# A change to a kernel

A Trainium2 kernel in Tile. Each change is traced through the code before it is run; then its result is given, and at the end why.

## The inputs

From the reference program:

~~~python
D_MODEL = 1024
BATCH = 1
SEQ = 512
DEPTH = 1
D_FF = 2816
NORM_EPS = 1e-6
SSD_HEAD_DIM = 64
SSD_HEADS = D_MODEL // SSD_HEAD_DIM
SSD_WIDTH = SSD_HEADS * SSD_HEAD_DIM
SSD_GROUPS = 2
SSD_STATE = 128
SSD_CONV = 4
SSD_CHUNK = 128
ATT_QK_DIM = 64
ATT_V_DIM = 2 * ATT_QK_DIM
ATT_HEADS = D_MODEL // ATT_V_DIM
ATT_WIDTH = ATT_HEADS * ATT_V_DIM
ATT_BLOCK = 128
MIX_WIDTH = SSD_WIDTH + ATT_WIDTH
CONV_CH = SSD_WIDTH + 2 * SSD_GROUPS * SSD_STATE
QK_WIDTH = ATT_HEADS * 2 * ATT_QK_DIM
IN_SIZES = (SSD_WIDTH, CONV_CH, SSD_HEADS, QK_WIDTH, QK_WIDTH, ATT_WIDTH)
IN_WIDTH = SSD_WIDTH + CONV_CH + SSD_HEADS + 2 * QK_WIDTH + ATT_WIDTH
kernel_name = "hymba_ssd_diffattn_macaron"
_drawn_inputs = setup_inputs
def setup_inputs(seed: int = 0) -> dict:
    key = jax.random.key(seed)
    ks = jax.random.split(key, 24)
    f32 = jnp.float32
    def nrm(k, shape, scale):
        return jax.random.normal(k, shape, f32) * scale
    def gain(k, shape):
        return 1.0 + 0.02 * jax.random.normal(k, shape, f32)
    dt0 = jnp.exp(jax.random.uniform(ks[9], (DEPTH, SSD_HEADS), f32, math.log(1e-3), math.log(1e-1)))
    dt_bias = dt0 + jnp.log(-jnp.expm1(-dt0))
    return {
        "x": jax.random.normal(ks[0], (BATCH, SEQ, D_MODEL), f32),
        "ffn1_norm_w": gain(ks[1], (DEPTH, D_MODEL)),
        "ffn1_w_gate": nrm(ks[2], (DEPTH, D_MODEL, D_FF), D_MODEL ** -0.5),
        "ffn1_w_up": nrm(ks[3], (DEPTH, D_MODEL, D_FF), D_MODEL ** -0.5),
        "ffn1_w_down": nrm(ks[4], (DEPTH, D_FF, D_MODEL), D_FF ** -0.5),
        "mix_norm_w": gain(ks[5], (DEPTH, D_MODEL)),
        "w_in": nrm(ks[6], (DEPTH, D_MODEL, IN_WIDTH), D_MODEL ** -0.5),
        "conv_w": nrm(ks[7], (DEPTH, SSD_CONV, CONV_CH), SSD_CONV ** -0.5),
        "conv_b": nrm(ks[8], (DEPTH, CONV_CH), 0.02),
        "dt_bias": dt_bias,
        "a_log": jnp.log(jax.random.uniform(ks[10], (DEPTH, SSD_HEADS), f32, 1.0, 16.0)),
        "d_skip": gain(ks[11], (DEPTH, SSD_HEADS)),
        "ssd_norm_w": gain(ks[12], (DEPTH, SSD_WIDTH)),
        "q_norm_w": gain(ks[13], (DEPTH, ATT_QK_DIM)),
        "k_norm_w": gain(ks[14], (DEPTH, ATT_QK_DIM)),
        "lambda_q1": nrm(ks[15], (DEPTH, ATT_QK_DIM), 0.1),
        "lambda_k1": nrm(ks[16], (DEPTH, ATT_QK_DIM), 0.1),
        "lambda_q2": nrm(ks[17], (DEPTH, ATT_QK_DIM), 0.1),
        "lambda_k2": nrm(ks[18], (DEPTH, ATT_QK_DIM), 0.1),
        "attn_subln_w": gain(ks[19], (DEPTH, ATT_V_DIM)),
        "w_out": nrm(ks[20], (DEPTH, MIX_WIDTH, D_MODEL), MIX_WIDTH ** -0.5),
        "ffn2_norm_w": gain(ks[21], (DEPTH, D_MODEL)),
        "ffn2_w_gate": nrm(ks[22], (DEPTH, D_MODEL, D_FF), D_MODEL ** -0.5),
        "ffn2_w_up": nrm(ks[23], (DEPTH, D_MODEL, D_FF), D_MODEL ** -0.5),
        "ffn2_w_down": nrm(jax.random.fold_in(key, 99), (DEPTH, D_FF, D_MODEL), D_FF ** -0.5),
    }
def setup_inputs(seed=0):
    import zlib
    import numpy as np
    out = dict(_drawn_inputs(seed))
    spreads = {}
    factors = {'ffn1_norm_w': 4.838,
     'conv_b': 3.971,
     'd_skip': 6.116,
     'ssd_norm_w': 5.592,
     'q_norm_w': 6.53,
     'k_norm_w': 6.83,
     'lambda_k1': 3.233,
     'lambda_k2': 5.079,
     'attn_subln_w': 6.822,
     'ffn2_norm_w': 8.0}
    for name, (base, spread) in spreads.items():
        noise = np.random.default_rng([zlib.crc32(name.encode()), seed]).standard_normal(out[name].shape)
        drawn = base * np.exp(spread * noise) if base else spread * noise
        out[name] = __import__('jax').numpy.asarray(drawn.astype(out[name].dtype))
    for name, factor in factors.items():
        out[name] = (out[name] * factor).astype(out[name].dtype)
    return out
~~~

## The kernel

This version passes the check below.

~~~python
from contextlib import ExitStack
import concourse.bass as bass
import concourse.tile as tile
from concourse import mybir
from concourse.masks import make_identity
from concourse._compat import with_exitstack
F32 = mybir.dt.float32
F32R = mybir.dt.float32r
BF16 = mybir.dt.bfloat16
I32 = mybir.dt.int32
AF = mybir.ActivationFunctionType
ALU = mybir.AluOpType
AX = mybir.AxisListType.X
PSUM = bass.MemoryType.PSUM
DRAM = bass.MemoryType.DRAM
P = 128
T = 512
NB = T // P
KD = 8
NF = 22
EPS = 1e-6
PARTS = (6, 8, 8)
LAMBDA_INIT = 0.2
C_N1, C_NM, C_N2, C_CW, C_CB, C_SUB = 0, 8, 16, 24, 72, 84
NCOL = 85
R_DTB, R_AL, R_DS, R_SN, R_QW, R_KW, R_LQ1, R_LK1, R_LQ2, R_LK2 = (
    0, 16, 32, 48, 1072, 1136, 1200, 1264, 1328, 1392)
NROW = 1456
@with_exitstack
def hymba_layer(ctx: ExitStack, tc: tile.TileContext, xT, gu1, dn1a, dn1b, wxbc, wdt, wz, wv, wqk,
                wo, gu2, dn2a, dn2b, cols, rows, out):
    nc = tc.nc
    V, S, G, PE = nc.vector, nc.scalar, nc.gpsimd, nc.tensor
    const = ctx.enter_context(tc.tile_pool(name="const", bufs=1))
    wpool = ctx.enter_context(tc.tile_pool(name="wpool", bufs=4))
    dram = ctx.enter_context(tc.tile_pool(name="dram", bufs=1, space=DRAM))
    psA = ctx.enter_context(tc.tile_pool(name="psA", bufs=2, space=PSUM))
    psJ = ctx.enter_context(tc.tile_pool(name="psJ", bufs=2, space=PSUM))
    psM = ctx.enter_context(tc.tile_pool(name="psM", bufs=2, space=PSUM))
    def pA(name):
        return psA.tile([P, 2, T], F32, tag="A", name=name)
    def pM(name, dt=F32):
        return psM.tile([P, T], dt, tag="M", name=name)
    def pJ(name):
        return psJ.tile([P, T], F32, tag="J", name=name)
    pieces = []
    for gu, dns in ((gu1, (dn1a, dn1b)), (gu2, (dn2a, dn2b))):
        lst = []
        f = 0
        for pi, n in enumerate(PARTS):
            for _ in range(n):
                lst += [(gu[f, 0], 1024), (gu[f, 1], 1024)]
                f += 1
            src = dns[0] if pi == 0 else dns[1][pi - 1]
            lst += [(src[d], n * P) for d in range(KD)]
        pieces.append(lst)
    mixp = [(wxbc[t], 1024) for t in (8, 9, 10, 11)]
    mixp += [(wdt, 128)]
    mixp += [(wxbc[t], 1024) for t in range(8)]
    mixp += [(wz[g, i], 1024) for g in range(4) for i in range(2)]
    mixp += [(wv[g, i], 1024) for g in range(4) for i in range(2)]
    mixp += [(wqk[h, i], 1024) for h in range(8) for i in range(2)]
    mixp += [(wo[d, 0], 1024) for d in range(6)] + [(wo[d, 1], 1024) for d in range(6)]
    mixp += [(wo[d, i], 1024) for d in (6, 7) for i in range(2)]
    pieces = pieces[0] + mixp + pieces[1]
    ready = []
    taken = [0]
    def prep(upto):
        while len(ready) < min(upto, len(pieces)):
            i = len(ready)
            src, n = pieces[i]
            raw = wpool.tile([P, 1024], F32, tag="raw", name=f"raw{i}", bufs=3)
            nc.sync.dma_start(raw[:, :n], src)
            hi = wpool.tile([P, 1024], F32R, tag="whi", name=f"whi{i}")
            lo = wpool.tile([P, 1024], F32R, tag="wlo", name=f"wlo{i}")
            S.copy(hi[:, :n], raw[:, :n])
            V.tensor_sub(lo[:, :n], raw[:, :n], hi[:, :n].bitcast(F32))
            ready.append((hi, lo))
    def piece(ahead=2):
        i = taken[0]
        taken[0] += 1
        prep(i + 1 + ahead)
        return ready[i]
    def blk(w, k, width=P):
        return w[:, k * width:(k + 1) * width]
    def mm3(ps, w, k, xh, xl, start, stop):
        hi, lo = blk(w[0], k), blk(w[1], k)
        PE.matmul(ps, lhsT=hi, rhs=xh, start=start, stop=False)
        PE.matmul(ps, lhsT=hi, rhs=xl, start=False, stop=False)
        PE.matmul(ps, lhsT=lo, rhs=xh, start=False, stop=stop)
    xpool_cm = tc.tile_pool(name="x1", bufs=1, side="right")
    xpool = xpool_cm.__enter__()
    x1 = [xpool.tile([P, T], F32, name=f"x1_{d}") for d in range(KD)]
    col = const.tile([P, NCOL], F32, name="col")
    S.dma_start(col, cols)
    for d in range(KD):
        (nc.sync if d % 2 else S).dma_start(x1[d], xT[d])
        if d == 1:
            prep(1)
    prep(3)
    row = const.tile([P, NROW], F32, name="row")
    G.dma_start(row, rows.partition_broadcast(P))
    ident = const.tile([P, P], F32, name="ident")
    make_identity(nc, ident)
    identr = const.tile([P, P], F32R, name="identr")
    V.tensor_copy(identr, ident)
    identb = const.tile([P, P], BF16, name="identb")
    V.tensor_copy(identb, ident)
    ones = const.tile([P, P], F32, name="ones")
    G.memset(ones, 1.0)
    triu = const.tile([P, P], F32, name="triu")
    G.memset(triu, 1.0)
    G.affine_select(triu, triu, pattern=[[1, P]], compare_op=ALU.is_ge, fill=0.0, base=0,
                    channel_multiplier=-1)
    cmask = const.tile([P, P], BF16, name="cmask")
    G.memset(cmask, 0.0)
    G.affine_select(cmask, cmask, pattern=[[-1, P]], compare_op=ALU.is_ge, fill=-1e30, base=0,
                    channel_multiplier=1)
    epst = const.tile([P, 1], F32, name="epst")
    G.memset(epst, EPS)
    xnpool = ctx.enter_context(tc.tile_pool(name="xn", bufs=1))
    tiny = ctx.enter_context(tc.tile_pool(name="tiny", bufs=2))
    def rsqrt(dst, v, shape, tag):
        y = tiny.tile(shape, F32, tag=f"rs_y{tag}", name="rs_y")
        t = tiny.tile(shape, F32, tag=f"rs_t{tag}", name="rs_t")
        ti = t.bitcast(I32)
        V.tensor_scalar(ti, v.bitcast(I32), 1, None, op0=ALU.arith_shift_right)
        V.tensor_scalar(y.bitcast(I32), ti, -1, 0x5F3759DF, op0=ALU.mult, op1=ALU.add)
        for it in range(3):
            V.tensor_mul(t, y, y)
            V.scalar_tensor_tensor(t, t, -0.5, v, op0=ALU.mult, op1=ALU.mult)
            V.scalar_tensor_tensor(dst if it == 2 else y, t, 1.5, y, op0=ALU.add, op1=ALU.mult)
    class Normed:
        def __init__(self, pool, wcol, name):
            self.xh = pool.tile([P, KD, T], F32R, tag="xnh", name=f"xh{name}")
            self.xl = pool.tile([P, KD, T], F32R, tag="xnl", name=f"xl{name}")
            self.wcol, self.name = wcol, name
            self.acc = const.tile([P, T], F32, tag="nacc", name=f"acc{name}")
            self.rbc = const.tile([P, T], F32, tag="rbc", name=f"rbc{name}")
        def add(self, d, x):
            w = col[:, self.wcol + d:self.wcol + d + 1]
            S.activation(self.xh[:, d, :], x, AF.Copy, scale=w)
            V.scalar_tensor_tensor(self.xl[:, d, :], x, w, self.xh[:, d, :].bitcast(F32),
                                   op0=ALU.mult, op1=ALU.subtract)
            if d == 0:
                S.activation(self.acc, x, AF.Square)
            else:
                sq = tiny.tile([P, T], F32, tag="sq", name="sq")
                S.activation(sq, x, AF.Square)
                G.tensor_add(self.acc, self.acc, sq)
        def finish(self):
            ps = pM(f"psr{self.name}")
            for j in range(NB):
                PE.matmul(ps[:, j:j + 1], lhsT=blk(self.acc, j), rhs=ones[:, 0:1], start=True, stop=True)
            self.v = tiny.tile([P, NB], F32, tag="nv", name=f"v{self.name}")
            V.tensor_scalar(self.v, ps[:, :NB], 1.0 / 1024, EPS, op0=ALU.mult, op1=ALU.add)
            self.r = tiny.tile([P, NB], F32, tag="nr", name=f"r{self.name}")
            rsqrt(self.r, self.v, [P, NB], "n")
            dg = tiny.tile([P, NB, P], F32, tag="sq", name="dg")
            pb = pM(f"psb{self.name}")
            for j in range(NB):
                V.tensor_scalar(dg[:, j, :], ident, self.r[:, j:j + 1], None, op0=ALU.mult)
                PE.matmul(blk(pb, j), lhsT=ones, rhs=dg[:, j, :], start=True, stop=True)
            S.copy(self.rbc, pb)
    def ffn(xn, x, done, name):
        with tc.tile_pool(name=f"ffn{name}", bufs=1) as hp, tc.tile_pool(name=f"fft{name}", bufs=2) as tp:
            f = 0
            for pi, n in enumerate(PARTS):
                hh = hp.tile([P, 8, T], F32R, tag="hh", name=f"hh{name}_{pi}")
                hl = hp.tile([P, 8, T], F32R, tag="hl", name=f"hl{name}_{pi}")
                for i in range(n):
                    ps = pA(f"gu{name}_{f}")
                    for g in range(2):
                        w = piece()
                        for k in range(KD):
                            mm3(ps[:, g, :], w, k, xn.xh[:, k, :], xn.xl[:, k, :], k == 0, k == KD - 1)
                    if f == 0:
                        xn.finish()
                    gr = tp.tile([P, T], F32, tag="gr", name="gr")
                    V.tensor_mul(gr, ps[:, 0, :], xn.rbc)
                    S.activation(gr, gr, AF.Silu)
                    ur = tp.tile([P, T], F32, tag="ur", name="ur")
                    V.tensor_mul(ur, ps[:, 1, :], xn.rbc)
                    V.tensor_mul(ur, ur, gr)
                    S.copy(hh[:, i, :], ur)
                    V.tensor_sub(hl[:, i, :], ur, hh[:, i, :].bitcast(F32))
                    f += 1
                for d in range(KD):
                    w = piece()
                    ps = pM(f"dn{name}_{pi}_{d}")
                    for k in range(n):
                        mm3(ps, w, k, hh[:, k, :], hl[:, k, :], k == 0, k == n - 1)
                    V.scalar_tensor_tensor(x[d], ps, 0.5, x[d], op0=ALU.mult, op1=ALU.add)
                    if pi == len(PARTS) - 1:
                        done(d)
    n1 = Normed(xnpool, C_N1, "1")
    for d in range(KD):
        n1.add(d, x1[d])
    xsave = dram.tile([KD, P, T], F32, name="xsave")
    nm = [None]
    def done1(d):
        if d == 0:
            nm[0] = Normed(xnpool, C_NM, "m")
        nm[0].add(d, x1[d])
        G.dma_start(xsave[d], x1[d])
    ffn(n1, x1, done1, "1")
    nm = nm[0]
    xpool_cm.__exit__(None, None, None)
    mix_cm = tc.tile_pool(name="mix", bufs=1)
    mix = mix_cm.__enter__()
    vh = mix.tile([P, NB, 1024], F32R, tag="vh", name="vh")
    vl = mix.tile([P, NB, 1024], F32R, tag="vl", name="vl")
    lam = const.tile([P, 1], F32, name="lam")
    wqk_row = const.tile([P, P], F32, name="wqk_row")
    arow = const.tile([P, 16], F32, name="arow")
    def small_consts():
        pr = tiny.tile([P, 2, 64], F32, tag="lamp", name="lamp")
        V.tensor_mul(pr[:, 0, :], row[:, R_LQ1:R_LQ1 + 64], row[:, R_LK1:R_LK1 + 64])
        V.tensor_mul(pr[:, 1, :], row[:, R_LQ2:R_LQ2 + 64], row[:, R_LK2:R_LK2 + 64])
        sm = tiny.tile([P, 2], F32, tag="lams", name="lams")
        V.tensor_reduce(sm, pr, axis=AX, op=ALU.add)
        S.activation(sm, sm, AF.Exp)
        V.tensor_sub(lam, sm[:, 0:1], sm[:, 1:2])
        V.tensor_scalar(lam, lam, LAMBDA_INIT, None, op0=ALU.add)
        for t in range(2):
            V.scalar_tensor_tensor(wqk_row[:, t * 64:(t + 1) * 64], row[:, R_QW:R_QW + 64], 0.125,
                                   row[:, R_KW:R_KW + 64], op0=ALU.mult, op1=ALU.mult)
        S.activation(arow, row[:, R_AL:R_AL + 16], AF.Exp)
        V.tensor_scalar(arow, arow, -1.0, None, op0=ALU.mult)
    ssd_cm = tc.tile_pool(name="ssd", bufs=1)
    ssd = ssd_cm.__enter__()
    xs = ssd.tile([P, NB, 1024], F32, name="xs")
    sz = ssd.tile([P, NB, 1024], F32, name="sz")
    bT = ssd.tile([P, 2, T], F32, name="bT")
    cT = ssd.tile([P, 2, T], F32, name="cT")
    btok = ssd.tile([P, NB, 2, P], F32, name="btok")
    dts = ssd.tile([P, NB, 16], F32, name="dts")
    acs = ssd.tile([P, NB, 16], F32, name="acs")
    ea = ssd.tile([P, NB, 16], F32, name="ea")
    dsd = ssd.tile([P, NB, 16], F32, name="dsd")
    cdec = ssd.tile([P, NB, 16], F32, name="cdec")
    acs_d = dram.tile([64, P], F32, name="acs_d")
    ysave = dram.tile([NB, 2, P, 4, P], F32, name="ysave")
    cv_cm = tc.tile_pool(name="conv", bufs=2)
    cv = cv_cm.__enter__()
    def conv_tile(t, ps):
        u = cv.tile([P, T + 3], F32, tag="u", name="u")
        G.memset(u[:, 0:3], 0.0)
        V.tensor_mul(u[:, 3:], ps, nm.rbc)
        a = cv.tile([P, T], F32, tag="a", name="a")
        def cw(i):
            c = C_CW + t * 4 + i
            return col[:, c:c + 1]
        V.tensor_scalar(a, u[:, 3:], cw(3), col[:, C_CB + t:C_CB + t + 1], op0=ALU.mult, op1=ALU.add)
        for i in range(3):
            V.scalar_tensor_tensor(a, u[:, i:i + T], cw(i), a, op0=ALU.mult, op1=ALU.add)
        if t >= 8:
            dst = (bT if t < 10 else cT)[:, t % 2, :]
        else:
            dst = cv.tile([P, T], F32, tag="xst", name="xst")
        S.activation(dst, a, AF.Silu)
        return dst
    def conv_tr(t, dst):
        if t < 10:
            pt = pM(f"xt{t}")
            for j in range(NB):
                PE.transpose(blk(pt, j), dst[:, j * P:(j + 1) * P], ident)
            o = xs[:, :, t * P:(t + 1) * P] if t < 8 else btok[:, :, t - 8, :]
            S.copy(o, pt.rearrange("p (a b) -> p a b", a=NB))
    def dt_proj():
        w = piece()
        ps = pM("psdt")
        for k in range(KD):
            hi, lo = blk(w[0], k, 16), blk(w[1], k, 16)
            PE.matmul(ps[:16, :], lhsT=hi, rhs=nm.xh[:, k, :], start=k == 0, stop=False)
            PE.matmul(ps[:16, :], lhsT=hi, rhs=nm.xl[:, k, :], start=False, stop=False)
            PE.matmul(ps[:16, :], lhsT=lo, rhs=nm.xh[:, k, :], start=False, stop=k == KD - 1)
        raw = cv.tile([16, T], F32, tag="dtr", name="dtr", bufs=1)
        S.copy(raw, ps[:16, :])
        pt = pM("psdtT")
        for j in range(NB):
            PE.transpose(pt[:, j * 16:(j + 1) * 16], raw[:, j * P:(j + 1) * P], ident[:16, :16])
        return pt
    def dt_finish(pt):
        sh = [P, NB, 16]
        def tt(name):
            return tiny.tile(sh, F32, tag=name, name=name, bufs=1)
        x = tt("dtx")
        V.tensor_tensor(x, pt[:, :64].rearrange("p (a b) -> p a b", a=NB),
                        nm.r.unsqueeze(2).to_broadcast(sh), op=ALU.mult)
        V.tensor_add(x, x, row[:, R_DTB:R_DTB + 16].unsqueeze(1).to_broadcast(sh))
        u = tt("dtu")
        V.scalar_tensor_tensor(u, x, -1.0, x, op0=ALU.mult, op1=ALU.max)
        S.activation(u, u, AF.Exp, scale=-1.0)
        s = tt("dt_s")
        V.tensor_scalar(s, u, 2.0, None, op0=ALU.add)
        V.reciprocal(s, s)
        V.tensor_mul(s, s, u)
        s2 = tt("dts2")
        V.tensor_mul(s2, s, s)
        p = tt("dtp")
        V.tensor_scalar(p, s2, 2.0 / 15, None, op0=ALU.mult)
        for k in range(6, 0, -1):
            V.scalar_tensor_tensor(p, p, 2.0 / (2 * k + 1), s2, op0=ALU.add, op1=ALU.mult)
        V.scalar_tensor_tensor(p, p, 2.0, s, op0=ALU.add, op1=ALU.mult)
        V.scalar_tensor_tensor(dts, x, 0.0, p, op0=ALU.max, op1=ALU.add)
        da = tt("dta")
        V.tensor_mul(da, dts, arow.unsqueeze(1).to_broadcast(sh))
        da = da.rearrange("p a b -> p (a b)")
        pc = pM("pscs")
        PE.matmul(pc[:, 0:64], lhsT=triu, rhs=da, start=True, stop=True)
        PE.matmul(pc[:, 64:128], lhsT=ones, rhs=da, start=True, stop=True)
        PE.matmul(pc[0:64, 128:256], lhsT=da, rhs=triu, start=True, stop=True)
        flat = lambda z: z.rearrange("p a b -> p (a b)")
        V.tensor_copy(flat(acs), pc[:, 0:64])
        S.activation(flat(ea), flat(acs), AF.Exp)
        V.tensor_sub(flat(dsd), pc[:, 64:128], flat(acs))
        S.activation(flat(dsd), flat(dsd), AF.Exp)
        S.activation(flat(cdec), pc[:, 64:128], AF.Exp)
        at = cv.tile([64, P], F32, tag="acsT", name="acsT", bufs=1)
        V.tensor_copy(at, pc[0:64, 128:256])
        nc.sync.dma_start(acs_d, at)
    order = [(8, 9), (10, 11), (0, 1), (2, 3), (4, 5), (6, 7)]
    pend = []
    for n, pair in enumerate(order):
        if n == 2:
            pt_dt = dt_proj()
            small_consts()
        ps = pA(f"xbc{n}")
        for i in range(2):
            w = piece()
            for k in range(KD):
                mm3(ps[:, i, :], w, k, nm.xh[:, k, :], nm.xl[:, k, :], k == 0, k == KD - 1)
            if n == 0 and i == 0:
                nm.finish()
        if n == 3:
            dt_finish(pt_dt)
        for t, dst in pend:
            conv_tr(t, dst)
        pend = [(t, conv_tile(t, ps[:, i, :])) for i, t in enumerate(pair)]
    last_conv = pend
    hr = const.tile([P, NB], F32, name="hr")
    V.tensor_scalar(hr, nm.r, 0.5, None, op0=ALU.mult)
    e2 = const.tile([P, NB], F32, name="e2")
    V.tensor_scalar(e2, nm.v, EPS, None, op0=ALU.mult)
    def tok_proj(name, cb):
        ws = [piece(), piece()]
        for half in range(2):
            ps = pJ(f"{name}_{half}")
            psv = ps.rearrange("p (b c) -> p b c", c=256)
            for jj in range(2):
                j = half * 2 + jj
                o = psv[:, jj, :]
                for k in range(KD):
                    w = ws[k // 4]
                    hi, lo = blk(w[0], k % 4, 256), blk(w[1], k % 4, 256)
                    xh, xl = nm.xh[:, k, j * P:(j + 1) * P], nm.xl[:, k, j * P:(j + 1) * P]
                    PE.matmul(o, lhsT=xh, rhs=hi, start=k == 0, stop=False)
                    PE.matmul(o, lhsT=xh, rhs=lo, start=False, stop=False)
                    PE.matmul(o, lhsT=xl, rhs=hi, start=False, stop=k == KD - 1)
                if jj == 1:
                    cb(half, psv)
                yield
    state = ssd.tile([P, 2, T], F32, name="state")
    sview = lambda a: a.rearrange("p (a b) -> p a b", b=64)
    def z_group(g):
        def cb(half, ps):
            for jj in range(2):
                j = half * 2 + jj
                zr = sz[:, j, g * 256:(g + 1) * 256]
                th = sb.tile([P, 256], F32, tag="th", name="th")
                S.activation(th, ps[:, jj, :], AF.Tanh, scale=hr[:, j:j + 1])
                S.activation(zr, ps[:, jj, :], AF.Copy, scale=hr[:, j:j + 1])
                V.scalar_tensor_tensor(zr, th, 1.0, zr, op0=ALU.add, op1=ALU.mult)
        return tok_proj(f"z{g}", cb)
    def v_group(g):
        def cb(half, ps):
            for jj in range(2):
                j = half * 2 + jj
                h = vh[:, j, g * 256:(g + 1) * 256]
                S.activation(h, ps[:, jj, :], AF.Copy, scale=nm.r[:, j:j + 1])
                V.scalar_tensor_tensor(vl[:, j, g * 256:(g + 1) * 256], ps[:, jj, :], nm.r[:, j:j + 1],
                                       h.bitcast(F32), op0=ALU.mult, op1=ALU.subtract)
        return tok_proj(f"v{g}", cb)
    def ssd_a(c, g):
        hs = slice(g * 8, g * 8 + 8)
        sh = [P, 8, 64]
        cs = slice(c * P, (c + 1) * P)
        ab = sb.tile([P, 8, P], F32, tag="ab", name="ab", bufs=3)
        nc.sync.dma_start(ab, acs_d[c * 16 + g * 8:c * 16 + g * 8 + 8, :].partition_broadcast(P))
        pcb = pM(f"cb{c}{g}")
        PE.matmul(pcb[:, :P], lhsT=bT[:, g, cs], rhs=cT[:, g, cs], start=True, stop=True)
        cbm = sb.tile([P, P], F32, tag="cbm", name="cbm")
        V.tensor_mul(cbm, pcb[:, :P], triu)
        for h in range(8):
            V.tensor_scalar(ab[:, h, :], ab[:, h, :], acs[:, c, g * 8 + h:g * 8 + h + 1], 0.0,
                            op0=ALU.subtract, op1=ALU.min)
        S.activation(ab, ab, AF.Exp)
        xg = sview(xs[:, c, g * 512:(g + 1) * 512])
        xdt = sb.tile(sh, F32, tag="xdt", name="xdt")
        G.tensor_tensor(xdt, xg, dts[:, c, hs].unsqueeze(2).to_broadcast(sh), op=ALU.mult)
        G.tensor_tensor(ab, ab, cbm.unsqueeze(1).to_broadcast([P, 8, P]), op=ALU.mult)
        xdd = None
        if c < NB - 1:
            xdd = sb.tile(sh, F32, tag="xdd", name="xdd", bufs=1)
            G.tensor_tensor(xdd, xdt, dsd[:, c, hs].unsqueeze(2).to_broadcast(sh), op=ALU.mult)
        y = sb.tile(sh, F32, tag="y", name="y")
        G.tensor_tensor(y, xg, row[:, R_DS + g * 8:R_DS + g * 8 + 8].unsqueeze(2).to_broadcast(sh), op=ALU.mult)
        return ab, xdt, xdd, y
    def ssd_b(c, g, m, xdt, xdd, y):
        hs = slice(g * 8, g * 8 + 8)
        sh = [P, 8, 64]
        cs = slice(c * P, (c + 1) * P)
        pd = pA(f"pd{c}{g}")
        if c > 0:
            PE.matmul(pd[:, 1, :], lhsT=cT[:, g, cs], rhs=state[:, g, :], start=True, stop=True)
            yo = sb.tile(sh, F32, tag="yo", name="yo", bufs=1)
            V.tensor_tensor(yo, sview(pd[:, 1, :]), ea[:, c, hs].unsqueeze(2).to_broadcast(sh), op=ALU.mult)
            G.tensor_add(y, y, yo)
        if c < NB - 1:
            pst = pM(f"st{c}{g}")
            PE.matmul(pst, lhsT=btok[:, c, g, :], rhs=xdd.rearrange("p a b -> p (a b)"), start=True, stop=True)
            st = sview(state[:, g, :])
            if c == 0:
                S.copy(st, sview(pst))
            else:
                V.tensor_tensor(st, st, cdec[:, c, hs].unsqueeze(2).to_broadcast(sh), op=ALU.mult)
                V.tensor_add(st, sview(pst), st)
        for h in range(8):
            PE.matmul(pd[:, 0, h * 64:(h + 1) * 64], lhsT=m[:, h, :], rhs=xdt[:, h, :], start=True, stop=True)
        V.tensor_tensor(y, sview(pd[:, 0, :]), y, op=ALU.add)
        zt = sview(sz[:, c, g * 512:(g + 1) * 512])
        V.tensor_mul(zt, zt, y)
        ss = tiny.tile([P, 1], F32, tag="ss", name=f"ss{c}")
        S.activation(y, zt, AF.Square, accum_out=ss)
        V.tensor_scalar(ss, ss, 1.0 / 512, EPS, op0=ALU.mult, op1=ALU.add)
        rr = tiny.tile([P, 1], F32, tag="ssr", name="ssr")
        rsqrt(rr, ss, [P, 1], "s")
        sl = slice(g * 512, (g + 1) * 512)
        V.scalar_tensor_tensor(sz[:, c, sl], sz[:, c, sl], rr, row[:, R_SN + g * 512:R_SN + (g + 1) * 512],
                               op0=ALU.mult, op1=ALU.mult)
    def ssd_c(c, g):
        yt = sb.tile([P, 4, P], F32, tag="yt", name="yt", bufs=1)
        pt = pM(f"yt{c}{g}")
        for i in range(4):
            PE.transpose(blk(pt, i), sz[:, c, g * 512 + i * P:g * 512 + (i + 1) * P], ident)
        S.copy(yt.rearrange("p a b -> p (a b)"), pt)
        G.dma_start(ysave[c, g], yt)
    steps = [(c, g) for g in range(2) for c in range(NB)]
    plan = [[], [], [0, 1], [2], [3], [4, 5], [6], [7]]
    fills = [z_group(g) for g in range(4)] + [v_group(g) for g in range(4)]
    st_a = {}
    done_c = [0]
    def drain_c(upto):
        while done_c[0] < upto:
            ssd_c(*steps[done_c[0]])
            done_c[0] += 1
    for n, fill in enumerate(fills):
        next(fill)
        if n == 0:
            for t, dst in last_conv:
                conv_tr(t, dst)
            cv_cm.__exit__(None, None, None)
            sb_cm = tc.tile_pool(name="ssdb", bufs=2)
            sb = sb_cm.__enter__()
            next(fill)
            st_a[0] = ssd_a(*steps[0])
            st_a[1] = None
        for s in plan[n]:
            next(fill, None)
            if st_a.get(s + 1) is None and s + 1 < 8:
                st_a[s + 1] = ssd_a(*steps[s + 1])
            ssd_b(*steps[s], *st_a[s])
            drain_c(s)
        for _ in fill:
            pass
    last_ssd = lambda: drain_c(8)
    sub = const.tile([P, 1], F32, name="sub")
    V.tensor_scalar(sub, col[:, C_SUB:C_SUB + 1], 1.0 - LAMBDA_INIT, None, op0=ALU.mult)
    def qk_half(h, half, ps):
        sq = at.tile([P, 2, 256], F32, tag="sq", name="sqk")
        S.activation(sq, ps, AF.Square)
        ss = tiny.tile([P, 2, 4], F32, tag="qss", name="qss")
        V.tensor_reduce(ss, sq.rearrange("p a (b c) -> p a b c", c=64), axis=AX, op=ALU.add)
        V.scalar_tensor_tensor(ss, ss, 1.0 / 64, e2[:, 2 * half:2 * half + 2].unsqueeze(2).to_broadcast([P, 2, 4]),
                               op0=ALU.mult, op1=ALU.add)
        rs = tiny.tile([P, 2, 4], F32, tag="qrs", name="qrs", bufs=6)
        rsqrt(rs, ss, [P, 2, 4], "q")
        qf = at.tile([P, 2, P], F32, tag="qf", name="qf")
        V.tensor_tensor(qf, ps[:, :, 0:P], wqk_row.unsqueeze(1).to_broadcast([P, 2, P]), op=ALU.mult)
        kf = at.tile([P, 2, 2, 64], F32, tag="kf", name="kf")
        V.tensor_tensor(kf, ps[:, :, P:].rearrange("p a (b c) -> p a b c", c=64),
                        rs[:, :, 2:4].unsqueeze(3).to_broadcast([P, 2, 2, 64]), op=ALU.mult)
        qf = qf.rearrange("p a (b c) -> p (a b) c", c=64)
        kf = kf.rearrange("p a b c -> p (a b) c")
        qs = at.tile([P, 4, 2, 64], F32R, tag="qs", name="qs", bufs=2)
        kh = at.tile([P, 4, 2, 64], F32R, tag="kh", name="kh", bufs=2)
        kl = at.tile([P, 4, 2, 64], F32R, tag="kl", name="kl", bufs=2)
        S.copy(qs[:, :, 0, :], qf)
        G.tensor_sub(qs[:, :, 1, :], qf, qs[:, :, 0, :].bitcast(F32))
        kd = kf.unsqueeze(2).to_broadcast([P, 4, 2, 64])
        S.copy(kh, kd)
        G.tensor_tensor(kl, kd, kh.bitcast(F32), op=ALU.subtract)
        qk[h].append((rs, qs, kh, kl))
    qk = {}
    def qk_proj(h):
        qk[h] = []
        return tok_proj(f"qk{h}", lambda half, ps: qk_half(h, half, ps))
    qkT = {}
    def qk_tr(h):
        res = []
        for t in range(2):
            for si, tag in enumerate(("qT", "khT", "klT")):
                pt = pM(f"{tag}{h}{t}", F32R)
                for j in range(NB):
                    s = qk[h][j // 2][1 + si]
                    PE.transpose(blk(pt, j), s[:, (j % 2) * 2 + t].rearrange("p a b -> p (a b)"), identr)
                d = at.tile([P, T], F32R, tag=f"{tag}{t}", name=tag)
                if si == 2:
                    V.tensor_copy(d, pt.bitcast(F32))
                else:
                    S.copy(d, pt.bitcast(F32))
                res.append(d)
        qkT[h] = res
    sm = {}
    def att_s(h, i):
        K = (i + 1) * P
        kc = max(K, 256)
        ps = pA(f"sc{h}{i}")
        for t in range(2):
            qT, khT, klT = qkT[h][3 * t:3 * t + 3]
            PE.matmul(ps[:, t, :kc], lhsT=blk(qT, i), rhs=khT[:, :kc], start=True, stop=False)
            PE.matmul(ps[:, t, :kc], lhsT=blk(qT, i), rhs=klT[:, :kc], start=False, stop=False)
            PE.matmul(ps[:, t, i * P:K], lhsT=identb, rhs=cmask, start=False, stop=True)
        rs = qk[h][i // 2][0][:, i % 2, :]
        nmx = tiny.tile([P, 2], F32, tag="nmx", name="nmx")
        V.tensor_reduce(nmx, ps[:, :, :K], axis=AX, op=ALU.max, negate=True)
        V.tensor_mul(nmx, nmx, rs[:, 0:2])
        pe = at.tile([P, 2, T], F32, tag="pe", name="pe", bufs=2)
        l = tiny.tile([P, 2], F32, tag="l", name="l")
        for t in range(2):
            S.activation(pe[:, t, :K], ps[:, t, :K], AF.Exp, bias=nmx[:, t:t + 1], scale=rs[:, t:t + 1],
                         accum_out=l[:, t:t + 1])
        V.reciprocal(l, l)
        V.scalar_tensor_tensor(l[:, 1:2], l[:, 1:2], -1.0, lam, op0=ALU.mult, op1=ALU.mult)
        V.tensor_scalar(pe[:, 0, :K], pe[:, 0, :K], l[:, 0:1], None, op0=ALU.mult)
        V.scalar_tensor_tensor(pe[:, 0, :K], pe[:, 1, :K], l[:, 1:2], pe[:, 0, :K], op0=ALU.mult, op1=ALU.add)
        sm[i] = pe
    def att_t(h, i):
        K = (i + 1) * P
        pe = sm[i]
        pt = pM(f"at{h}{i}")
        for kb in range(i + 1):
            PE.transpose(blk(pt, kb), pe[:, 0, kb * P:(kb + 1) * P], ident)
        pv = pt[:, :K].rearrange("p (a b) -> p a b", b=P)
        dh = atH[:, 0:i + 1, i * P:(i + 1) * P]
        S.copy(dh, pv)
        V.tensor_tensor(atL[:, 0:i + 1, i * P:(i + 1) * P], pv, dh.bitcast(F32), op=ALU.subtract)
    osqs = {}
    def att_av(h):
        po = pM(f"o{h}")
        for kb in range(NB):
            n0 = min(kb * P, 256)
            st = dict(lhsT=vh[:, kb, h * P:(h + 1) * P])
            PE.matmul(po[:, n0:], rhs=atH[:, kb, n0:], start=kb == 0, stop=False, **st)
            PE.matmul(po[:, n0:], rhs=atL[:, kb, n0:], start=False, stop=False, **st)
            PE.matmul(po[:, n0:], lhsT=vl[:, kb, h * P:(h + 1) * P], rhs=atH[:, kb, n0:], start=False,
                      stop=kb == NB - 1)
        osq = at.tile([P, T], F32, tag="osq", name="osq")
        S.activation(osq, po, AF.Square)
        S.activation(oT[:, h, :], po, AF.Copy, scale=sub[:, 0:1])
        osqs[h] = osq
    def att_n(h):
        osq = osqs[h]
        pm = pM(f"om{h}")
        PE.matmul(pm, lhsT=ones, rhs=osq, start=True, stop=True)
        y0 = osq
        v = at.tile([P, T], F32, tag="ov", name="ov")
        V.tensor_scalar(v, pm, 1.0 / 128, EPS, op0=ALU.mult, op1=ALU.add)
        S.activation(y0, v, AF.Ln)
        S.activation(y0, y0, AF.Exp, scale=-0.5)
        G.tensor_mul(v, v, y0)
        G.tensor_mul(v, v, y0)
        G.tensor_scalar(v, v, -0.5, 1.5, op0=ALU.mult, op1=ALU.add)
        G.tensor_mul(v, v, y0)
        V.tensor_mul(oT[:, h, :], oT[:, h, :], v)
    yhl = []
    def y_split():
        yh = xnpool.tile([P, KD, T], F32R, tag="xnh", name="yh")
        yl = xnpool.tile([P, KD, T], F32R, tag="xnl", name="yl")
        for t in range(KD):
            yt = at.tile([P, T], F32, tag="yt", name="yt", bufs=2)
            nc.sync.dma_start(yt.rearrange("p (a b) -> p a b", a=NB),
                              ysave[:, t // 4, :, t % 4, :].rearrange("a p b -> p a b"))
            S.copy(yh[:, t, :], yt)
            V.tensor_sub(yl[:, t, :], yt, yh[:, t, :].bitcast(F32))
        yhl.extend((yh, yl))
    wo_ps = {}
    def wo_part(d, half):
        w = piece()
        ps = wo_ps[d]
        sh_, sl_ = yhl if half == 0 else ohl
        for k in range(KD):
            mm3(ps, w, k, sh_[:, k, :], sl_[:, k, :], half == 0 and k == 0, half == 1 and k == KD - 1)
            if k == 3:
                yield
        yield
    fillers = []
    def fill():
        while fillers:
            try:
                next(fillers[0])
                return
            except StopIteration:
                fillers.pop(0)
    f0 = qk_proj(0)
    next(f0)
    last_ssd()
    sb_cm.__exit__(None, None, None)
    ssd_cm.__exit__(None, None, None)
    at_cm = tc.tile_pool(name="att", bufs=1)
    at = at_cm.__enter__()
    S.preload_act_table_set("natural_log_exp_and_others")
    oT = at.tile([P, KD, T], F32, tag="oT", name="oT")
    atH = at.tile([P, NB, T], F32R, name="atH")
    atL = at.tile([P, NB, T], F32R, name="atL")
    G.memset(atH[:, 3, 256:384].bitcast(F32), 0.0)
    G.memset(atL[:, 3, 256:384].bitcast(F32), 0.0)
    for _ in f0:
        pass
    fillers += [qk_proj(h) for h in range(1, 8)]
    fill()
    fill()
    for h in range(8):
        if h == 6:
            pass
        qk_tr(h)
        fill()
        if h > 0:
            att_av(h - 1)
        att_s(h, 0)
        att_s(h, 1)
        if h > 0:
            att_n(h - 1)
        fill()
        if h == 6:
            y_split()
            wo_ps[0], wo_ps[1] = pJ("wo0"), pJ("wo1")
            fillers += [wo_part(0, 0), wo_part(1, 0)]
        att_t(h, 0)
        att_s(h, 2)
        att_t(h, 1)
        fill()
        att_s(h, 3)
        att_t(h, 2)
        fill()
        att_t(h, 3)
    att_av(7)
    for d in (2, 4):
        pa = pA(f"wo{d}")
        wo_ps[d], wo_ps[d + 1] = pa[:, 0, :], pa[:, 1, :]
    for d in range(2, 6):
        fillers.append(wo_part(d, 0))
    fill()
    att_n(7)
    ohl = []
    oh = mix.tile([P, KD, T], F32R, tag="vh", name="oh")
    ol = mix.tile([P, KD, T], F32R, tag="vl", name="ol")
    for h in range(8):
        S.copy(oh[:, h, :], oT[:, h, :])
        V.tensor_sub(ol[:, h, :], oT[:, h, :], oh[:, h, :].bitcast(F32))
    ohl.extend((oh, ol))
    at_cm.__exit__(None, None, None)
    x2pool = ctx.enter_context(tc.tile_pool(name="x2", bufs=1, side="right"))
    x2 = [x2pool.tile([P, T], F32, name=f"x2_{d}") for d in range(KD)]
    for d in range(KD):
        G.dma_start(x2[d], xsave[d])
    n2 = Normed(x2pool, C_N2, "2")
    def wo_done(d):
        V.tensor_tensor(x2[d], wo_ps[d], x2[d], op=ALU.add)
        n2.add(d, x2[d])
    while fillers:
        fill()
    for d in range(6):
        for _ in wo_part(d, 1):
            pass
        wo_done(d)
    for d in (6, 7):
        wo_ps[d] = pJ(f"wo{d}")
        for half in range(2):
            for _ in wo_part(d, half):
                pass
        wo_done(d)
    mix_cm.__exit__(None, None, None)
    def done2(d):
        nc.sync.dma_start(out[d], x2[d])
    ffn(n2, x2, done2, "2")
def kernel(**inputs):
    import numpy as np
    import concourse.bacc as bacc
    from concourse.bass_utils import run_bass_kernel_spmd
    a = {k: np.asarray(v) for k, v in inputs.items()}
    def c(v):
        return np.ascontiguousarray(v)
    arrays = {}
    arrays["xT"] = c(a["x"][0].T.reshape(KD, P, T))
    def stat(w):
        k, n = w.shape[0] // P, w.shape[1] // P
        return c(w.reshape(k, P, n, P).transpose(2, 1, 0, 3))
    def ffn(i):
        g, u, d = (a[f"ffn{i}_w_{s}"][0] for s in ("gate", "up", "down"))
        gu = c(np.stack([stat(g), stat(u)], 1).reshape(NF, 2, P, 1024))
        d = stat(d)
        da = c(d[:, :, :PARTS[0]].reshape(KD, P, PARTS[0] * P))
        db = c(np.stack([d[:, :, 6:14], d[:, :, 14:22]]).reshape(2, KD, P, 1024))
        return gu, da, db
    arrays["gu1"], arrays["dn1a"], arrays["dn1b"] = ffn(1)
    w = a["w_in"][0]
    wz, wx, wd, wq, wk, wv = np.split(w, [1024, 2560, 2576, 3600, 4624], axis=1)
    arrays["wxbc"] = stat(wx).reshape(12, P, 1024)
    arrays["wdt"] = c(wd.reshape(KD, P, 16).transpose(1, 0, 2).reshape(P, 128))
    def mov(m):
        g = m.shape[1] // 256
        return c(m.reshape(2, 4, P, g, 256).transpose(3, 0, 2, 1, 4).reshape(g, 2, P, 1024))
    arrays["wz"] = mov(wz)
    arrays["wv"] = mov(wv)
    arrays["wqk"] = mov(c(np.stack([wq.reshape(1024, 8, P), wk.reshape(1024, 8, P)], 2)).reshape(1024, 2048))
    arrays["wo"] = c(stat(a["w_out"][0]).reshape(KD, P, 2, 1024).transpose(0, 2, 1, 3))
    arrays["gu2"], arrays["dn2a"], arrays["dn2b"] = ffn(2)
    def cl(v):
        return v.reshape(-1, P).T
    arrays["cols"] = c(np.concatenate([
        cl(a["ffn1_norm_w"][0]), cl(a["mix_norm_w"][0]), cl(a["ffn2_norm_w"][0]),
        a["conv_w"][0].reshape(4, 12, P).transpose(2, 1, 0).reshape(P, 48),
        cl(a["conv_b"][0]), cl(a["attn_subln_w"][0])], 1))
    arrays["rows"] = c(np.concatenate([a[n][0] for n in (
        "dt_bias", "a_log", "d_skip", "ssd_norm_w", "q_norm_w", "k_norm_w",
        "lambda_q1", "lambda_k1", "lambda_q2", "lambda_k2")]))
    nc = bacc.Bacc("TRN2", target_bir_lowering=False, num_devices=1)
    args = [nc.dram_tensor(f"in_{n}", v.shape, mybir.dt.from_np(v.dtype), kind="ExternalInput").ap()
            for n, v in arrays.items()]
    args.append(nc.dram_tensor("out_x", (KD, P, T), F32, kind="ExternalOutput").ap())
    with tile.TileContext(nc) as tc:
        hymba_layer(tc, *args)
    r = run_bass_kernel_spmd(nc, [{f"in_{n}": v for n, v in arrays.items()}], core_ids=[0])
    y = r.results[0]["out_x"]
    return c(y.reshape(KD * P, T).T).reshape(1, T, KD * P)
~~~

## The check

Each version is built for the chip and then run in the instruction-level simulator with its race detector on. The run must end, and the outputs must be finite and agree with the reference within bounds. A version can fail by a data race, a semaphore race, a deadlock, NaN or inf, wrong values, a read of memory that it has not written, or a refusal by the build. The simulator fills memory that was never written with NaN and refuses most reads of bytes that still belong to an earlier tile. Tile gives a tile its slot at its first write; tiles of one tag take their slots in the order in which the code first writes them, while other ready work may be reordered; a deadlock over slots is found when the kernel is built.

## Change 1, to the kernel above

~~~diff
--- before.py
+++ after.py
@@ -740,7 +740,7 @@
     args = [nc.dram_tensor(f"in_{n}", v.shape, mybir.dt.from_np(v.dtype), kind="ExternalInput").ap()
             for n, v in arrays.items()]
     args.append(nc.dram_tensor("out_x", (KD, P, T), F32, kind="ExternalOutput").ap())
-    with tile.TileContext(nc) as tc:
+    with tile.TileContext(nc, linearize=True) as tc:
         hymba_layer(tc, *args)
     r = run_bass_kernel_spmd(nc, [{f"in_{n}": v for n, v in arrays.items()}], core_ids=[0])
     y = r.results[0]["out_x"]
~~~

### Trace

1. The diff has one hunk. `tile.TileContext(nc)` becomes `tile.TileContext(nc, linearize=True)`. No shape, index, tag, bank or `bufs` value changes. It alters only the order in which instructions are emitted. The meaning of the option is not printed. The name says that instructions keep the code's order. The Trainium skill does not say more.

2. With reordering gone, a new condition applies. Each tile's first write must come after the last access, in code order, of the tile whose slot it takes. Does every tag keep this? A tag with N slots must never have N+1 tiles live in code order.

3. Weights: `whi`/`wlo` have 4 slots and `piece()` calls `prep(i + 1 + 2)`. In `ffn`, pieces i, i+1 and i+2 are live, 3 of 4. In `tok_proj`, `ws = [piece(), piece()]` keeps i and i+1 in use while i+3 has been written, 4 of 4. Piece i+4 is written only by the next generator's `piece()`, after `ws` was last read. `raw` is consumed inside its own `prep` trip. Weights fit.

4. FFN and norm: `xnh`/`xnl` have one slot. `nm` is created in `done1(0)` at pi = 2, after the last gate/up matmul of `n1`. `rbc` is rewritten in `nm.finish()`, after the last `V.tensor_mul(ur, ps[:, 1, :], xn.rbc)`. `nr` has 2 slots, and `nm.r` is the second tile. These close.

5. Conv: does `pt_dt` keep an M slot too long? It is written at n = 2 and read by `dt_finish(pt_dt)` at n = 3. In between, `conv_tr` for pair (10, 11) allocates nothing because of `if t < 10`. `xst` has 2 slots, and `conv_tr` reads both tiles before the next two `conv_tile` calls. Closed.

6. SSD: `ab` has 3 slots. `ssd_a(s+1)` runs before `ssd_b(s)`, so 2 are live. `xdt` and `y` have 2 slots with 2 live. `xdd` has `bufs=1`: is `ssd_a(1)` written before `ssd_b(0)` reads `xdd(0)`? At n = 0, `st_a[0] = ssd_a(*steps[0])` writes it. At n = 2, s = 0, `st_a[s + 1] = ssd_a(*steps[s + 1])` comes first, and (1, 0) has c < 3, so a second `xdd` is written. Only after that does `ssd_b(*steps[0], ...)` read the first in `rhs=xdd.rearrange(...)`. With one slot, code order makes `G.tensor_tensor(xdd, ...)` of step 1 wait for a PE matmul that comes after it. In free order that matmul is ready and can go ahead. In linear order this is a cycle.

7. Is there a second such place? Attention: `qs`, `kh` and `kl` have `bufs=2`, one tile per half. `f0` produces qs(0,0) and qs(0,1). Two `fill()` calls then run before the loop. The first reaches yield 1 of `qk_proj(1)` (half 0, jj 0). The second reaches jj = 1, where `cb(half, psv)` calls `qk_half(1, 0, ps)`, whose `S.copy(qs[:, :, 0, :], qf)` opens a third tile. Slot 0 still belongs to qs(0,0), last read in `qk_tr(0)` by `PE.transpose(blk(pt, j), s[...], identr)`, later in the code. This is the same cycle.

8. A middle trip agrees: before `qk_tr(h)`, 2 + 4h fills have run, so half 0 of head h+1 has been written while both halves of head h are unread by `qk_tr(h)`. For h = 7 no further projection exists.

9. Remaining tags: `pe` has 2 slots and its order s0, s1, t0, s2, t1, s3, t2, t3 keeps at most 2 live. `qrs` has 6 slots with at most 3 live. J for `wo0`/`wo1` opens after fill 28, when `qk_proj(7)` has made its last read. These close.

10. Weighing: the passing version can step past both places because a blocked first write does not stop later ready work. A linear order removes that freedom. Step 6's `xdd` cycle comes first and step 7's `qs` cycle would follow. Neither depends on timing, since slots, order and reads are fixed in the code. No data race or stale value arises, because the writer waits for the release. The forecast is a slot deadlock, found when the kernel is built. The remaining doubt is whether the option truly holds code order.

Verdict before the run: it deadlocks (chance of passing: 5 in 100).

### Result

The version deadlocked.

~~~text
DeadlockException: Deadlock detected!
Tile xdd_3568 (needed by I-3569, InstTensorTensor from kernel.py::406) is waiting for a slot of tag 'xdd' (without tag= or offset=, a tile's tag is its name) of pool 'ssdb' (bufs=1); all of that tag's slots are held by xdd_3294.
If the tiles on a line above must be live at the same time, raise bufs= for their tag or give some of them another tag.
  line 743, in kernel: with tile.TileContext(nc, linearize=True) as tc:
~~~

## Trying a fix

Step 6 found this fault: `xdd_3568`, needed by I-3569, waits for the only slot of tag `xdd` in `ssdb`, held by `xdd_3294`. Writing `xdd` in `ssd_b` leaves one live. The `qs`, `kh`, `kl` surplus of step 7 is mended by a later `fill()`.

~~~diff
--- before.py
+++ after.py
@@ -401,12 +401,8 @@
         G.tensor_tensor(xdt, xg, dts[:, c, hs].unsqueeze(2).to_broadcast(sh), op=ALU.mult)
         G.tensor_tensor(ab, ab, cbm.unsqueeze(1).to_broadcast([P, 8, P]), op=ALU.mult)
-        xdd = None
-        if c < NB - 1:
-            xdd = sb.tile(sh, F32, tag="xdd", name="xdd", bufs=1)
-            G.tensor_tensor(xdd, xdt, dsd[:, c, hs].unsqueeze(2).to_broadcast(sh), op=ALU.mult)
         y = sb.tile(sh, F32, tag="y", name="y")
         G.tensor_tensor(y, xg, row[:, R_DS + g * 8:R_DS + g * 8 + 8].unsqueeze(2).to_broadcast(sh), op=ALU.mult)
-        return ab, xdt, xdd, y
-    def ssd_b(c, g, m, xdt, xdd, y):
+        return ab, xdt, y
+    def ssd_b(c, g, m, xdt, y):
         hs = slice(g * 8, g * 8 + 8)
         sh = [P, 8, 64]
@@ -419,4 +415,6 @@
             G.tensor_add(y, y, yo)
         if c < NB - 1:
+            xdd = sb.tile(sh, F32, tag="xdd", name="xdd", bufs=1)
+            G.tensor_tensor(xdd, xdt, dsd[:, c, hs].unsqueeze(2).to_broadcast(sh), op=ALU.mult)
             pst = pM(f"st{c}{g}")
             PE.matmul(pst, lhsT=btok[:, c, g, :], rhs=xdd.rearrange("p a b -> p (a b)"), start=True, stop=True)
@@ -631,5 +629,4 @@
     fillers += [qk_proj(h) for h in range(1, 8)]
     fill()
-    fill()
     for h in range(8):
         if h == 6:
@@ -645,4 +642,5 @@
         fill()
         if h == 6:
+            fill()
             y_split()
             wo_ps[0], wo_ps[1] = pJ("wo0"), pJ("wo1")
~~~

Each `xdd` is now written and read within one `ssd_b`. Before `qk_tr(h)` 1 + 4h fills have run, so head h+1 has no `qs` yet. The fill moved before `y_split()` makes 28, so `qk_proj(7)` ends before `yh` takes the `xnh` slot. No space is added. The other tags appear to close in code order; an overlooked one is the remaining risk. Chance of passing: 87 in 100.

The patched version passed the check.

The run confirms that every slot closes in linear order; the patched version was not run on a chip. It cures the fault and keeps `linearize=True`. It gives up preparing `xdd` one step ahead, and issues one fill later up to trip 6. "Before `qk_tr(h)` 1 + 4h fills have run" holds for h = 0 to 6; before `qk_tr(7)` 30 have run. No run tested the `fill()` hunks alone.

## Why change 1 failed

The deciding rule comes from Tile's settled behaviour and the message: a slot is given at first write and is freed only after every access of its tile. In linear order a reader placed later in the code cannot free a slot for an earlier write. Before the change other ready work could be reordered, so the first `ssd_b` could go ahead of the blocked write.

On a chip. The build stops while the instructions are being ordered, so no program exists and nothing reaches a chip.

The trace in hindsight. The forecast was right. Step 6 decided it.

Steps 1, 2 and 10 took the meaning of `linearize` from its name; the result bears out that it binds the order. Step 7's second cycle recounts correctly: three `qs` tiles, both halves of head 0 and half 0 of head 1, precede `qk_tr(0)`, against `bufs=2`. The build stopped earlier, so no message shows it. The patched version removes both overlaps at once and passes, which agrees with step 7 but does not test it alone.

To carry over. Software-pipelined calls such as `ssd_a(s + 1)` before `ssd_b(s)` are where one slot may have sufficed only through reordering.
